# Rework of the kernel's tail: last expert block kept in the quarter-ordered column layout, a shorter Newton step, regrouped final norms, and reordered output stores

A Trainium2 kernel in raw Bass, reviewed for correctness before it was run.

## The reference

~~~python
import math
import jax
import jax.numpy as jnp
from jax import lax
import numpy as np
D_MODEL = 1024
BATCH = 1
SEQ = 1024
DEPTH = 1
DEC_BATCH = 1
DEC_SEQ = 32
PAST_LEN = 2048
CHUNK = 64
D_MIX = D_MODEL
D_MLSTM = D_MIX // 2
N_MLSTM_HEADS = 4
DH = D_MLSTM // N_MLSTM_HEADS
D_POOL = D_MIX - D_MLSTM
POOL_WINDOWS = (2, 4, 8, 16)
N_POOL_GROUPS = len(POOL_WINDOWS)
D_POOL_GROUP = D_POOL // N_POOL_GROUPS
POOL_STATE = max(POOL_WINDOWS) - 1
D_IN = 4 * D_MLSTM + 2 * N_MLSTM_HEADS + D_POOL
N_EXPERT_GROUPS = 4
EXPERTS_PER_GROUP = 4
N_EXPERTS = N_EXPERT_GROUPS * EXPERTS_PER_GROUP
TOP_K_INNER = 2
D_EXPERT = 512
EPS = 1e-6
M_INIT = -1e30
kernel_name = "hymba_mlstm_multipool_hiermoe_stream_step"
def rmsnorm(x, g):
    xf = x.astype(jnp.float32)
    r = lax.rsqrt(jnp.mean(xf * xf, axis=-1, keepdims=True) + EPS)
    return (xf * r).astype(x.dtype) * g
def mlstm_chunk_step(carry, inp):
    C, n, m = carry
    q, k, v, gi, lf = inp
    L = q.shape[2]
    b = jnp.cumsum(lf, axis=-1)
    causal = jnp.tril(jnp.ones((L, L), dtype=bool))
    log_d = jnp.where(causal, b[..., :, None] - b[..., None, :] + gi[..., None, :], -jnp.inf)
    log_inter = b + m[..., None]
    m_t = jnp.maximum(log_inter, jnp.max(log_d, axis=-1))
    d = jnp.exp(log_d - m_t[..., None])
    inter = jnp.exp(log_inter - m_t)
    s = jnp.einsum('bhtd,bhsd->bhts', q, k) * d
    num = inter[..., None] * jnp.einsum('bhtd,bhdv->bhtv', q, C) + jnp.einsum('bhts,bhsv->bhtv', s, v)
    den = inter * jnp.einsum('bhtd,bhd->bht', q, n) + jnp.sum(s, axis=-1)
    h = num / jnp.maximum(jnp.abs(den), jnp.exp(-m_t))[..., None]
    m_new = m_t[..., -1]
    w_s = jnp.exp(b[..., -1:] - b + gi - m_new[..., None])
    decay = jnp.exp(b[..., -1] + m - m_new)
    C_new = decay[..., None, None] * C + jnp.einsum('bhs,bhsd,bhsv->bhdv', w_s, k, v)
    n_new = decay[..., None] * n + jnp.einsum('bhs,bhsd->bhd', w_s, k)
    return (C_new, n_new, m_new), h
def mlstm_run(q, k, v, gi, lf, C, n, m):
    L = q.shape[2]
    if L <= CHUNK:
        (C, n, m), h = mlstm_chunk_step((C, n, m), (q, k, v, gi, lf))
        return h, C, n, m
    def to_chunks(a):
        a = a.reshape(a.shape[0], a.shape[1], L // CHUNK, CHUNK, *a.shape[3:])
        return jnp.moveaxis(a, 2, 0)
    (C, n, m), hs = lax.scan(mlstm_chunk_step, (C, n, m),
                             (to_chunks(q), to_chunks(k), to_chunks(v), to_chunks(gi), to_chunks(lf)))
    h = jnp.moveaxis(hs, 0, 2).reshape(q.shape)
    return h, C, n, m
def pool_mix(u, buf, pos0, pool_w, pool_scale):
    B, L, _ = u.shape
    full = jnp.concatenate([buf.astype(u.dtype), u], axis=1)
    uf = full.astype(jnp.float32)
    cs = jnp.concatenate([jnp.zeros((B, 1, D_POOL), jnp.float32), jnp.cumsum(uf, axis=1)], axis=1)
    pos = pos0 + jnp.arange(L)
    outs = []
    for g, w in enumerate(POOL_WINDOWS):
        sl = slice(g * D_POOL_GROUP, (g + 1) * D_POOL_GROUP)
        s = cs[:, POOL_STATE + 1:POOL_STATE + 1 + L, sl] - cs[:, POOL_STATE + 1 - w:POOL_STATE + 1 - w + L, sl]
        cnt = jnp.minimum(pos + 1, w).astype(jnp.float32)
        dlt = s / cnt[None, :, None] - uf[:, POOL_STATE:, sl]
        outs.append(jnp.einsum('bld,de->ble', dlt, pool_w[g].astype(jnp.float32)))
    out = jnp.concatenate(outs, axis=-1) * pool_scale.astype(jnp.float32)
    return out.astype(u.dtype), full[:, -POOL_STATE:, :]
def hier_moe(x, w_rg, b_rg, w_re, b_re, w_gate, w_up, w_down):
    B, L, _ = x.shape
    pg = jax.nn.softmax(jnp.einsum('bld,dg->blg', x, w_rg).astype(jnp.float32) + b_rg, axis=-1)
    pg_top, g_idx = lax.top_k(pg, 1)
    le = (jnp.einsum('bld,de->ble', x, w_re).astype(jnp.float32) + b_re).reshape(B, L, N_EXPERT_GROUPS, EXPERTS_PER_GROUP)
    le = jnp.take_along_axis(le, g_idx[..., None], axis=-2)[..., 0, :]
    pe = jax.nn.softmax(le, axis=-1)
    pv, pi = lax.top_k(pe, TOP_K_INNER)
    pv = pv / jnp.sum(pv, axis=-1, keepdims=True)
    inner = jnp.einsum('blk,blke->ble', pv, jax.nn.one_hot(pi, EXPERTS_PER_GROUP, dtype=jnp.float32))
    gates = (pg_top[..., None] * jax.nn.one_hot(g_idx[..., 0], N_EXPERT_GROUPS, dtype=jnp.float32)[..., None]
             * inner[..., None, :]).reshape(B, L, N_EXPERTS).astype(x.dtype)
    y = jnp.zeros_like(x)
    for e in range(N_EXPERTS):
        hid = jax.nn.silu(x @ w_gate[e]) * (x @ w_up[e])
        y = y + gates[..., e:e + 1] * (hid @ w_down[e])
    return y
def trunk_layer(x, C, n, m, buf, pos0, norm1_g, w_in, b_gates, mh_norm_g, pool_w, pool_scale, w_out,
                norm2_g, w_rg, b_rg, w_re, b_re, w_gate, w_up, w_down):
    B, L, _ = x.shape
    H = N_MLSTM_HEADS
    h = rmsnorm(x, norm1_g)
    p = h @ w_in
    def heads(a):
        return a.reshape(B, L, H, DH).transpose(0, 2, 1, 3).astype(jnp.float32)
    q = heads(p[..., 0:D_MLSTM])
    k = heads(p[..., D_MLSTM:2 * D_MLSTM]) * (DH ** -0.5)
    v = heads(p[..., 2 * D_MLSTM:3 * D_MLSTM])
    o = p[..., 3 * D_MLSTM:4 * D_MLSTM].astype(jnp.float32)
    bg = b_gates.astype(jnp.float32)
    gi = (p[..., 4 * D_MLSTM:4 * D_MLSTM + H].astype(jnp.float32) + bg[:H]).transpose(0, 2, 1)
    lf = jax.nn.log_sigmoid(p[..., 4 * D_MLSTM + H:4 * D_MLSTM + 2 * H].astype(jnp.float32) + bg[H:]).transpose(0, 2, 1)
    u = p[..., 4 * D_MLSTM + 2 * H:]
    hm, C, n, m = mlstm_run(q, k, v, gi, lf, C, n, m)
    hm = hm * lax.rsqrt(jnp.mean(hm * hm, axis=-1, keepdims=True) + EPS)
    hm = hm.transpose(0, 2, 1, 3).reshape(B, L, D_MLSTM) * mh_norm_g.astype(jnp.float32) * jax.nn.sigmoid(o)
    hp, buf = pool_mix(u, buf, pos0, pool_w, pool_scale)
    mix = jnp.concatenate([hm.astype(x.dtype), hp], axis=-1)
    x = x + mix @ w_out
    x = x + hier_moe(rmsnorm(x, norm2_g), w_rg, b_rg, w_re, b_re, w_gate, w_up, w_down)
    return x, C, n, m, buf
def setup_inputs(seed: int = 0) -> dict:
    key = jax.random.key(seed)
    ks = jax.random.split(key, 24)
    f32 = jnp.float32
    H = N_MLSTM_HEADS
    def nrm(k, shape, scale):
        return jax.random.normal(k, shape, f32) * scale
    b_gates = jnp.concatenate([nrm(ks[8], (DEPTH, H), 0.1),
                               jnp.linspace(3.0, 6.0, H, dtype=f32)[None, :] + nrm(ks[9], (DEPTH, H), 0.1)], axis=-1)
    return {
        'x_prompt': nrm(ks[0], (BATCH, SEQ, D_MODEL), 1.0),
        'x_sample': nrm(ks[1], (DEC_BATCH, DEC_SEQ, D_MODEL), 1.0),
        'state_mlstm_C': nrm(ks[2], (DEPTH, DEC_BATCH, H, DH, DH), 0.05),
        'state_mlstm_n': nrm(ks[3], (DEPTH, DEC_BATCH, H, DH), 0.05),
        'state_mlstm_m': nrm(ks[4], (DEPTH, DEC_BATCH, H), 1.0),
        'cache_pool': nrm(ks[5], (DEPTH, DEC_BATCH, POOL_STATE, D_POOL), 1.0),
        'norm1_g': 1.0 + nrm(ks[6], (DEPTH, D_MODEL), 0.02),
        'w_in': nrm(ks[7], (DEPTH, D_MODEL, D_IN), D_MODEL ** -0.5),
        'b_gates': b_gates,
        'mh_norm_g': 1.0 + nrm(ks[10], (DEPTH, D_MLSTM), 0.02),
        'pool_w': nrm(ks[11], (DEPTH, N_POOL_GROUPS, D_POOL_GROUP, D_POOL_GROUP), D_POOL_GROUP ** -0.5),
        'pool_scale': 1.0 + nrm(ks[12], (DEPTH, D_POOL), 0.1),
        'w_out': nrm(ks[13], (DEPTH, D_MIX, D_MODEL), D_MIX ** -0.5),
        'norm2_g': 1.0 + nrm(ks[14], (DEPTH, D_MODEL), 0.02),
        'w_router_group': nrm(ks[15], (DEPTH, D_MODEL, N_EXPERT_GROUPS), D_MODEL ** -0.5),
        'b_router_group': nrm(ks[16], (DEPTH, N_EXPERT_GROUPS), 0.01),
        'w_router_expert': nrm(ks[17], (DEPTH, D_MODEL, N_EXPERTS), D_MODEL ** -0.5),
        'b_router_expert': nrm(ks[18], (DEPTH, N_EXPERTS), 0.01),
        'w_gate': nrm(ks[19], (DEPTH, N_EXPERTS, D_MODEL, D_EXPERT), D_MODEL ** -0.5),
        'w_up': nrm(ks[20], (DEPTH, N_EXPERTS, D_MODEL, D_EXPERT), D_MODEL ** -0.5),
        'w_down': nrm(ks[21], (DEPTH, N_EXPERTS, D_EXPERT, D_MODEL), D_EXPERT ** -0.5),
        'norm_f_g': 1.0 + nrm(ks[22], (D_MODEL,), 0.02),
    }
def reference(x_prompt, x_sample, state_mlstm_C, state_mlstm_n, state_mlstm_m, cache_pool,
              norm1_g, w_in, b_gates, mh_norm_g, pool_w, pool_scale, w_out, norm2_g,
              w_router_group, b_router_group, w_router_expert, b_router_expert,
              w_gate, w_up, w_down, norm_f_g):
    B = x_prompt.shape[0]
    H = N_MLSTM_HEADS
    xp, xs = x_prompt, x_sample
    Cp_l, np_l, mp_l, bp_l = [], [], [], []
    Cs_l, ns_l, ms_l, bs_l = [], [], [], []
    for l in range(DEPTH):
        lw = (norm1_g[l], w_in[l], b_gates[l], mh_norm_g[l], pool_w[l], pool_scale[l], w_out[l], norm2_g[l],
              w_router_group[l], b_router_group[l], w_router_expert[l], b_router_expert[l],
              w_gate[l], w_up[l], w_down[l])
        C0 = jnp.zeros((B, H, DH, DH), jnp.float32)
        n0 = jnp.zeros((B, H, DH), jnp.float32)
        m0 = jnp.full((B, H), M_INIT, jnp.float32)
        buf0 = jnp.zeros((B, POOL_STATE, D_POOL), xp.dtype)
        xp, Cp, np_, mp, bp = trunk_layer(xp, C0, n0, m0, buf0, 0, *lw)
        xs, Cs, ns, ms, bs = trunk_layer(xs, state_mlstm_C[l].astype(jnp.float32), state_mlstm_n[l].astype(jnp.float32),
                                         state_mlstm_m[l].astype(jnp.float32), cache_pool[l], PAST_LEN, *lw)
        Cp_l.append(Cp); np_l.append(np_); mp_l.append(mp); bp_l.append(bp)
        Cs_l.append(Cs); ns_l.append(ns); ms_l.append(ms); bs_l.append(bs)
    y_prompt = rmsnorm(xp, norm_f_g)
    y_sample = rmsnorm(xs, norm_f_g)
    return (y_prompt, y_sample,
            jnp.stack(Cp_l), jnp.stack(np_l), jnp.stack(mp_l), jnp.stack(bp_l),
            jnp.stack(Cs_l), jnp.stack(ns_l), jnp.stack(ms_l), jnp.stack(bs_l))
_drawn_inputs = setup_inputs
def setup_inputs(seed=0):
    import zlib
    import numpy as np
    out = dict(_drawn_inputs(seed))
    spreads = {}
    factors = {'mh_norm_g': 3.517,
     'b_router_group': 5.02,
     'b_router_expert': 25.015,
     'norm_f_g': 8.017,
     'norm2_g': 3.296}
    for name, (base, spread) in spreads.items():
        noise = np.random.default_rng([zlib.crc32(name.encode()), seed]).standard_normal(out[name].shape)
        drawn = base * np.exp(spread * noise) if base else spread * noise
        out[name] = jnp.asarray(drawn.astype(out[name].dtype))
    for name, factor in factors.items():
        out[name] = (out[name] * factor).astype(out[name].dtype)
    return out
~~~

## The kernel before

This version passed the check below.

Parts that the change does not touch are left out, as marked.

~~~python
import concourse.bass as bass
from concourse import mybir
from contextlib import ExitStack
def hymba_step(nc, x_prompt, x_sample, state_C, state_n, state_m, cache_pool, norm1_g, w_in, b_gates,
               mh_norm_g, pool_w, pool_scale, w_out, norm2_g, w_rg, b_rg, w_re, b_re,
               w_gate, w_up, w_down, norm_f_g,
               y_prompt, y_sample, C_prompt, n_prompt, m_prompt, pool_prompt,
               C_sample, n_sample, m_sample, pool_sample):
    F32, I32, U32 = mybir.dt.float32, mybir.dt.int32, mybir.dt.uint32
    ALU, ACT, AX = mybir.AluOpType, mybir.ActivationFunctionType, mybir.AxisListType
    P = 128
    D = x_prompt.shape[2]
    SEQ, DEC = x_prompt.shape[1], x_sample.shape[1]
    H, DH = state_C.shape[2], state_C.shape[3]
    DM = H * DH
    NG, GW = pool_w.shape[1], pool_w.shape[2]
    HIST = cache_pool.shape[2]
    DIN = w_in.shape[2]
    NE, FE = w_gate.shape[1], w_gate.shape[3]
    EG = w_rg.shape[2]
    EPG = NE // EG
    EPS = 1e-6
    M_INIT = -1e30
    KD = D // P
    KF = FE // P
    NT = SEQ // P + 1
    LAST = NT - 1
    DECP = 1
    TILE = [0, NT - 1] + list(range(1, NT - 1))
    ROWS = [DEC if t == DECP else P for t in range(NT)]
    START = [TILE[t] * P for t in range(NT)]
    PAIR = P + DEC
    TOK = SEQ + DEC
    V1 = DH + 1
    Q0, K0, V0, O0, G0, U0 = 0, DM, 2 * DM, 3 * DM, 4 * DM, 4 * DM + 2 * H
    NP, RP, NQ = 5, 30, 4
    BLOCK = NP * RP
    PIECE = D // NQ
    MAXB = -(-TOK // BLOCK)
    CAP = MAXB * BLOCK
    SLOTS = ((30, 1), (30, 1), (26, 6), (27, 2), (28, 2), (30, 2))
    NS = sum(n for _, n in SLOTS)
    SIZES = [NP * r for r, n in SLOTS for _ in range(n)] + [BLOCK] * (NE - NS)
    NB = 2 * NE + 1
    assert NB >= NE + max((2 * TOK - m * min(SIZES)) // BLOCK + m for m in range(NE + 1))
    assert CAP >= min(SIZES) + -(-(TOK - min(SIZES)) // BLOCK) * BLOCK
    TABLE = -(-(NE * CAP + 32 * NP) // P) * P
    NR = EG + NE
    YB = ((5, 0, 3), (6, 3, 6), (7, 6, 8))
    GB = (2, 3, 4, 0)
    KH, FH = KD // 2, KF // 2
    ids_d = nc.dram_tensor("ids_d", [TABLE, 2], F32).ap()
    h2_d = nc.dram_tensor("h2_d", [TOK + 1, D], F32).ap()
    ab_d = nc.dram_tensor("ab_d", [2, H, P], F32).ap()
    z_d = nc.dram_tensor("z_d", [TOK + 1, D], F32).ap()
    z_q = z_d.rearrange("t (q d) -> (t q) d", q=NQ)
    ctx = ExitStack()
    with ctx:
        def sb(name, shape, dt=F32):
            return ctx.enter_context(nc.sbuf_tensor(name, shape, dt))
        def sem(name):
            return ctx.enter_context(nc.semaphore(name))
# ... lines 63 to 65 left out
        wu = win[:, KD * FE:2 * KD * FE].rearrange("p (k f) -> p k f", k=KD)
        wd = win[:, 2 * KD * FE:2 * KD * FE + KF * D].rearrange("p (k d) -> p k d", k=KF)
        wout = sb("wout", [P, KD, D])
        xbuf = sb("xbuf", [P, 4, D])
# ... lines 70 to 126 left out
        HM = sb("HM", [P, P])
# ... lines 128 to 132 left out
        slotf = sb("slotf", [P, 2, NT])
        fs = sb("fs", [P, 5, NT + 2])
        idraw = sb("idraw", [P, NP, 2])[:, :, :]
        idt = sb("idt", [P, NP], I32)[:, :]
# ... lines 137 to 142 left out
        RS = sorted(set(r for r, _ in SLOTS))
# ... lines 144 to 146 left out
        NEAR = 4096.0
# ... lines 148 to 155 left out
        tabi = sb("tabi", [1, 2 * (NB + 1) + 2], I32)
        off = 2 * KD * FE + KF * D
        xg = wout[:, 0:2, :].rearrange("p a b -> p (a b)")[:, 0:NP * PIECE].rearrange("p (a d) -> p a d", a=NP)
        xgT = wout[:, 2:4, :].rearrange("p a b -> p (a b)")[:, 0:KD * NP * 32].rearrange(
            "p (k a i) -> p k a i", k=KD, a=NP)
        yrow = wout[:, 4:6, :].rearrange("p a b -> p (a b)")[:, 0:NP * PIECE].rearrange("p (a d) -> p a d", a=NP)
        hid = win[:, off:off + KF * BLOCK].rearrange("p (k n) -> p k n", k=KF)
        off += KF * BLOCK
        sgl = win[:, off:off + 2 * BLOCK].rearrange("p (k n) -> p k n", k=2)
        off += 2 * BLOCK
# ... lines 166 to 168 left out
        off += NP
        fid = win[:, off:off + 4].rearrange("p (a n) -> p a n", n=2)
        off += 4
        fcol = win[:, off:off + 4].rearrange("p (a n) -> p a n", n=2)
# ... lines 173 to 177 left out
        PICKED = (LAST - 1, LAST)
        xp = [win[:, (15 + i) * D:(16 + i) * D].rearrange("p (k f) -> p k f", k=KD) for i in range(2)]
        xg1 = win[:, 17 * D:17 * D + NP * PIECE].rearrange("p (a d) -> p a d", a=NP)
        pick = [win[:, 19 * D + i * BLOCK:19 * D + (i + 1) * BLOCK].rearrange("p (a i) -> p a i", a=NP) for i in range(2)]
        PICKB = ((2, 0, 3), (3, 3, 6), (0, 6, 8))
        yb = [win[:, t * D:(t + 1) * D] for t in range(NT)]
        fb = [win[:, (15 + i) * D:(16 + i) * D] for i in range(2)]
        fy = [win[:, (17 + i) * D:(18 + i) * D] for i in range(2)]
        scrap = win[:, 19 * D:20 * D]
        FROWS = ((NP - 1) * RP, RP)
        FBANK = ((5, 6), (7, 1))
        nfg = wout[:, 6, :]
        GROUPS = (range(0, 2), range(2, 3), range(3, 5), range(5, NT))
        xa = [xn[:, :], xn2[:, :]] + [m[:, :, :].rearrange("p k t -> p (k t)")[:, 0:D] for m in (hT, h2T, mixT)]
        xa += [xbuf[:, t % 4, :] for t in range(NT - 4, NT)]
        B = [ctx.enter_context(nc.psum_tensor(f"bank{i}", [P, 512], F32)) for i in range(8)]
        def bank(i, rows, a, b):
            return B[i][0:rows, 0:a * b].rearrange("p (a b) -> p a b", a=a)
        x_in = [sem(f"x_in{i}") for i in range(4)]
        names = ["win_v", "win_o", "win_q", "win_k", "win_gu", "wout_in", "g1_in", "ident_ready", "small_in", "late_in", "ids_zeroed", "h2_filled",
                 "consts", "pool_step", "act_step", "dve_step",
                 "rs0", "xn_ready", "xT_done", "hT_ready", "v_done", "v_ready", "o_done", "eo_ready",
# ... lines 200 to 204 left out
                 "u_ready", "dlt_ready", "pm_done", "mixb_ready", "out0_done", "out_done", "x1_ready", "rs20",
                 "xn2_ready", "x1_stored", "h2_stored", "h2T_done", "h2T_ready", "lo_done", "lgT_ready", "lg_done",
                 "lo_read", "rexp_in", "rexp", "route_ready", "rank_done", "rank_read", "slot_ready",
                 "scat0", "scat1", "hist_done", "hist_ready", "ul_ready", "ulT_done", "ul_out", "nT_done", "nT_out",
                 "stores", "table_ready"]
        S = {n: sem(n) for n in names}
        gathered = sem("gathered")
        first = [sem(f"first{c}") for c in range(NP)]
        z_rows = [sem(f"z_rows{t}") for t in range(NT)]
        y_out, y_last = sem("y_out"), sem("y_last")
        last_done, base_in = sem("last_done"), sem("base_in")
        base_ready = sem("base_ready")
        mixed, fs1, fo_ready = sem("mixed"), sem("fs1"), sem("fo_ready")
        rolled, y_gated, added = sem("rolled"), sem("y_gated"), sem("added")
        fid_in, f_step = sem("fid_in"), sem("f_step")
        xp_ready, pick_ready, picked = sem("xp_ready"), sem("pick_ready"), sem("picked")
        turned, base_scaled = sem("turned"), sem("base_scaled")
        w_loaded = [sem(f"w_loaded{c}") for c in range(6)]
        ids_in, carried = sem("ids_in"), sem("carried")
        xt_raw, gx_ready = sem("xt_raw"), sem("gx_ready")
        gu_half, gu_done = sem("gu_half"), sem("gu_done")
        silu_ready, hid_ready, d0_used = sem("silu_ready"), sem("hid_ready"), sem("d0_used")
        dn_done, y_ready = sem("dn_done"), sem("y_ready")
        fs0, yo_ready, nf_in = sem("fs0"), sem("yo_ready"), sem("nf_in")
        def hT_of(t, k):
            return hT[:, k, P:PAIR] if t == DECP else hT[:, k, 0:P]
# ... lines 231 to 235 left out
        PAIRED = ((4, 0), (6, 1), (2, 5))
        def pair_of(which, t, n):
            b3, b1 = PAIRED[which]
            c0, c1 = (P, PAIR) if t == DECP else (0, P)
            return (B[b3][:, 0:3 * PAIR].rearrange("p (a b) -> p a b", a=3)[:, :, c0:c1] if n == 0
                    else B[b1][:, 0:PAIR].rearrange("p (a b) -> p a b", a=1)[:, :, c0:c1])
        def turn_a(t):
            return 2 + t % 2
# ... lines 244 to 249 left out
        OG = (DM + 2 * H) // 2
# ... lines 251 to 255 left out
        SMALL, LATE = 6, 8
        @block.sync
        def _(sp):
# ... lines 259 to 267 left out
            sp.dma_start(win_v[:, :, U0:DIN], w_src[:, :, U0:DIN]).then_inc(S["win_gu"], 16)
            def small(dst, src):
                sp.dma_start(dst, src, allow_slow_non_contiguous=True).then_inc(S["small_in"], 16)
            small(bgt[:, :], b_gates[0:1, :].broadcast_to([P, 2 * H]))
            small(mhg[:, :], mh_norm_g[0:1, :].broadcast_to([P, DM]))
# ... lines 273 to 276 left out
            load_x(2)
            def late(dst, src):
                sp.dma_start(dst, src, allow_slow_non_contiguous=True).then_inc(S["late_in"], 16)
            late(psc[:, :], pool_scale[0, :].rearrange("(k p) -> p k", p=P))
            late(g2[:, :], norm2_g[0, :].rearrange("(k p) -> p k", p=P))
# ... lines 282 to 290 left out
            for rows in (h2_d, z_d):
                sp.dma_start(rows[TOK, :].rearrange("(p n) -> p n", p=P), wr[:, 0, NR:NR + D // P]).then_inc(S["ids_zeroed"], 16)
            load_x(3)
            def load_gate_up(e, half):
# ... lines 295 to 304 left out
            def spread_a(t):
                R = ROWS[t]
# ... lines 307 to 313 left out
            for t in range(NT):
                R = ROWS[t]
# ... lines 316 to 356 left out
            after(sp, "stores", 16 * 8)
            sp.dma_start(nfg, norm_f_g.rearrange("(a d) -> a d", a=1).broadcast_to([P, D])).then_inc(nf_in, 16)
            sp.wait_ge(added, 16 * NP * (sooner + 2))
            for t in range(NT):
# ... lines 361 to 363 left out
        def _(pool):
# ... lines 365 to 406 left out
            def pool_mean(t):
                R = ROWS[t]
# ... lines 409 to 432 left out
            def causal(t):
                R = ROWS[t]
# ... lines 435 to 437 left out
            def scatter(t):
                R = ROWS[t]
# ... lines 440 to 446 left out
            h2_q = h2_d.rearrange("t (q d) -> (t q) d", q=NQ)
            def gather_tokens(to, dst=xg):
                for c in range(NP):
                    g.indirect_dma_start(out=dst[:, c, :], out_offset=None, in_=h2_q,
# ... lines 451 to 486 left out
            def scatter_rows():
                for c in range(NP):
                    g.indirect_dma_start(out=z_q, out_offset=bass.IndirectOffsetOnAxis(ap=idp[:, c:c + 1].bitcast(U32), axis=0),
                                         in_=yrow[:, c, :], in_offset=None, compute_op=ALU.add,
                                         bounds_check=NQ * TOK - 1, oob_is_err=False).then_inc(added, 16)
            def add_block(k, r, n, first=False):
                if not first:
# ... lines 494 to 533 left out
            fetch_block(3, 6)
            after(pool, "x1_stored", 16 * NQ * NT)
            def turn(k, r, first=False):
                load_ids(row_of(k + 3))
# ... lines 538 to 540 left out
            k0 = 2
            for c, (r, count) in enumerate(SLOTS[1:]):
                end = sooner + 1 if c == len(SLOTS) - 2 else k0 + count
                with pool.Fori(k0, end) as k:
# ... lines 545 to 549 left out
            for a in range(NP):
                i, at = (0, a * RP) if a < NP - 1 else (1, 0)
                pool.dma_start(fid[at:at + RP, i, :], pieces[a]).then_inc(fid_in, 16)
            pool.wait_ge(carried, 7 * sooner + 13)
            add_block(sooner + 2, RP, 7 * sooner + 13)
            pool.wait_ge(fid_in, 16 * NP)
            f = [0]
            def flink(ins):
                f[0] += 1
                ins.then_inc(f_step, 1)
                pool.wait_ge(f_step, f[0])
            flink(g.tensor_scalar(fcol[:, :, 0], fid[:, :, 0], 1.0 / NQ, None, ALU.mult))
            flink(g.tensor_scalar(fcol[:, :, 1], fcol[:, :, 0], float(SEQ), float(4 * SEQ), ALU.is_lt, ALU.mult))
            flink(g.tensor_tensor(fcol[:, :, 1], fcol[:, :, 1], fcol[:, :, 0], ALU.add))
            flink(g.tensor_scalar(fcol[:, :, 1], fcol[:, :, 1], -float(SEQ), None, ALU.add))
            flink(g.tensor_copy(frow, fcol))
            pool.wait_ge(added, 16 * NP * (sooner + 2))
            carry_wait()
            for i, n in enumerate(FROWS):
                g.indirect_dma_start(out=fb[i][0:n, :], out_offset=None, in_=z_d, in_offset=bass.IndirectOffsetOnAxis(
                    ap=frow[0:n, i, 0:1].bitcast(U32), axis=0)).then_inc(base_in, 16)
            for t in range(NT):
                R = ROWS[t]
                pool.wait_ge(yo_ready, t + 1)
                dst = y_prompt[0, START[t]:START[t] + R, :] if t != DECP else y_sample[0, :, :]
                pool.dma_start(dst, yb[t][0:R, :]).then_inc(y_out, 16)
            pool.wait_ge(y_out, 16 * NT)
            for at, i in enumerate((1, 0)):
                n = FROWS[i]
                pool.wait_ge(fo_ready, at + 1)
                stand(2 + i)
                for c, (dst, rows) in enumerate(((y_prompt[0], SEQ), (y_sample[0], DEC))):
                    g.indirect_dma_start(out=dst, out_offset=bass.IndirectOffsetOnAxis(
                        ap=frow[0:n, i, c:c + 1].bitcast(U32), axis=0), in_=fy[i][0:n, :], in_offset=None,
                        bounds_check=rows - 1, oob_is_err=False).then_inc(y_last, 16)
            pool.wait_ge(y_last, 16 * 4)
        @block.scalar
        def _(act):
            step = [0]
            def link(ins):
                step[0] += 1
                ins.then_inc(S["act_step"], 1)
                act.wait_ge(S["act_step"], step[0])
            a = nc.scalar
            def rsqrt_start(src, rows, c, n, scale, done):
                link(a.activation(sm[0:rows, c:c + n], src, ACT.Ln, bias=epst[0:rows, :], scale=scale))
                a.activation(sm[0:rows, c + n:c + 2 * n], sm[0:rows, c:c + n], ACT.Exp, scale=-0.5).then_inc(S[done], 1)
            def norm_in(t):
                R = ROWS[t]
                act.wait_ge(x_in[t % 4], 16 * (t // 4 + 1))
                after(act, "xn_ready", t)
                after(act, "xT_done", t)
                link(a.activation(xn[0:R, :], xbuf[0:R, t % 4, :], ACT.Square, accum_out=sm[0:R, 0:1]))
                rsqrt_start(sm[0:R, 0:1], R, 1, 1, 1.0 / D, "rs0")
            def v_out(t):
                R, b = ROWS[t], t % 2
                after(act, "v_done", t + 1)
                if t == DECP:
                    for h in range(H):
                        last = a.activation(vaug[0:R, b, h, 0:DH], B[turn_a(t)][R * h:R * h + R, 0:DH], ACT.Copy)
                    last.then_inc(S["v_ready"], 1)
                    return
                a.activation(vaug[0:R, b, :, 0:DH], bank(turn_a(t), R, H, DH), ACT.Copy).then_inc(S["v_ready"], 1)
            def o_out(t):
                R, b = ROWS[t], t % 2
# ... lines 615 to 624 left out
            def decay_matrix(t):
                R = ROWS[t]
# ... lines 627 to 631 left out
            def route_exps(t):
                R = ROWS[t]
                after(act, "rexp_in", t + 1)
                a.activation(rt[0:R, 24:28], rt[0:R, 20:24], ACT.Exp, accum_out=rt[0:R, 28:29])
                a.activation(rt[0:R, 30:31], rt[0:R, 29:30], ACT.Exp).then_inc(S["rexp"], 1)
            def q_k_pair():
# ... lines 638 to 644 left out
            def u_pair():
                after(act, "u_done", 2)
                for t in (0, DECP):
                    R, b = ROWS[t], t % 2
                    a.activation(ubuf[:, b, 0:3, HIST:HIST + R], pair_of(2, t, 0), ACT.Copy)
                    a.activation(ubuf[:, b, 3:4, HIST:HIST + R], pair_of(2, t, 1), ACT.Copy).then_inc(S["u_ready"], 1)
            def q_k(t):
                R, b = ROWS[t], t % 2
                after(act, "q_done", t + 1)
                a.activation(qT[:, b, :, 0:R], bank(turn_a(t), P, H, R), ACT.Copy).then_inc(S["q_ready"], 1)
                after(act, "k_done", t + 1)
                a.activation(kT[:, b, :, 0:R], bank(turn_b(t), P, H, R), ACT.Copy, scale=DH ** -0.5).then_inc(S["k_ready"], 1)
            def gates_u(t):
                R, b = ROWS[t], t % 2
# ... lines 659 to 668 left out
                after(act, "dlt_ready", t)
                a.activation(ubuf[:, b, :, HIST:HIST + R], bank(turn_a(t), P, NG, R), ACT.Copy).then_inc(S["u_ready"], 1)
            def head_norm(t):
                R = ROWS[t]
# ... lines 673 to 676 left out
            def head_exps(t):
                R = ROWS[t]
# ... lines 679 to 684 left out
            def mix_a(t):
                R = ROWS[t]
                after(act, "hmt2_done", t + 1)
                a.activation(mixT[:, 0:H, 0:R], bank(4, P, H, R), ACT.Copy).then_inc(S["mixa_ready"], 1)
            def norm_2(t):
                R = ROWS[t]
# ... lines 691 to 703 left out
            for i in range(NT + 2):
# ... lines 705 to 728 left out
                if DECP < i < NT:
                    q_k(i)
                if i < NT and i != 1:
                    gates_u(i)
                if 1 <= i <= NT:
# ... lines 734 to 740 left out
            for n in range(2):
                last = a.activation(uout[:, n, :], B[4 + n][0:HIST, :], ACT.Copy)
            last.then_inc(S["ul_out"], 1)
            after(act, "nT_done", 1)
            a.activation(gt[:, :, :], B[6][0:H, 0:2 * P].rearrange("p (a b) -> p a b", a=2), ACT.Copy
                         ).then_inc(S["nT_out"], 1)
            after(act, "state_ready", NT)
# ... lines 748 to 751 left out
            after(act, "nT_out", 1)
            for n, no in enumerate((n_prompt, n_sample)):
                act.dma_start(no[0, 0], gt[:, n, :]).then_inc(S["stores"], 16)
            after(act, "ul_out", 1)
# ... lines 756 to 758 left out
            def expert(j, r):
                n = NP * r
                for f in range(KF):
                    act.wait_ge(gu_done, 4 * j + (f + 1))
                    act.wait_ge(hid_ready, 4 * j + max(f - 1, 0))
                    a.activation(sgl[:, f % 2, 0:n], B[GB[f]][:, 0:n], ACT.Silu).then_inc(silu_ready, 1)
            j0 = 1
            for r, count in SLOTS:
                with act.Fori(j0, j0 + count) as j:
                    expert(j, r)
                j0 += count
            after(act, "table_ready", 1)
            nblocks = act.value_load(tabi[0:1, 2 * (NB + 1):2 * (NB + 1) + 1], min_val=NE, max_val=NB)
            with act.Fori(NS + 1, nblocks + 1) as j:
                expert(j, RP)
            act.preload_act_table_set("natural_log_exp_and_others")
            def natural(x, rows):
                return x[0:rows, :].rearrange("p (m q i) -> p q m i", m=KD, q=NQ)
            def quarters(x, rows):
                return x[0:rows, :].rearrange("p (q m i) -> p q m i", m=KD, q=NQ)
            for n, group in enumerate(GROUPS):
                c0, c1 = group[0], group[-1] + 1
                for t in group:
                    R = ROWS[t]
                    act.wait_ge(z_rows[t], 16)
                    link(a.activation(scrap[0:R, :], xa[t][0:R, :], ACT.Square, accum_out=fs[0:R, 0, t:t + 1]))
                link(a.activation(fs[:, 1, c0:c1], fs[:, 0, c0:c1], ACT.Ln, bias=epst[:, :], scale=1.0 / D))
                a.activation(fs[:, 2, c0:c1], fs[:, 1, c0:c1], ACT.Exp, scale=-0.5).then_inc(fs0, 1)
                if n == 2:
                    act.wait_ge(base_in, 16 * 2)
                    for i, rows in enumerate(FROWS):
                        a.activation(natural(fy[i], rows), quarters(fb[i], rows), ACT.Copy).then_inc(base_ready, 1)
            for at, i in enumerate((1, 0)):
                n = FROWS[i]
                act.wait_ge(mixed, at + 1)
                link(a.activation(scrap[0:n, :], fy[i][0:n, :], ACT.Square, accum_out=fs[0:n, 0, NT + i:NT + i + 1]))
            link(a.activation(fs[:, 1, NT:NT + 2], fs[:, 0, NT:NT + 2], ACT.Ln, bias=epst[:, :], scale=1.0 / D))
            a.activation(fs[:, 2, NT:NT + 2], fs[:, 1, NT:NT + 2], ACT.Exp, scale=-0.5).then_inc(fs1, 1)
        @block.vector
        def _(dve):
            step = [0]
            def link(ins):
                step[0] += 1
                ins.then_inc(S["dve_step"], 1)
                dve.wait_ge(S["dve_step"], step[0])
            v = nc.vector
            def wide(x, shape):
                return x.unsqueeze(2).broadcast_to(shape)
            def newton(rows, ss, y0, c, n, scale):
                t1, t2 = sm[0:rows, c:c + n], sm[0:rows, c + n:c + 2 * n]
                link(v.tensor_scalar(t1, ss, scale, EPS, ALU.mult, ALU.add))
                link(v.tensor_tensor(t2, y0, y0, ALU.mult))
                link(v.tensor_tensor(t2, t2, t1, ALU.mult))
                link(v.tensor_scalar(t2, t2, -0.5, 1.5, ALU.mult, ALU.add))
                link(v.tensor_tensor(t1, t2, y0, ALU.mult))
                return t1
            def norm_x(t):
                R = ROWS[t]
# ... lines 817 to 820 left out
            def h_evac(t):
                R = ROWS[t]
# ... lines 823 to 830 left out
            def h2_evac(t):
                R = ROWS[t]
# ... lines 833 to 854 left out
            def mix_start(t):
                R = ROWS[t]
# ... lines 857 to 867 left out
            def decayed(t):
                R = ROWS[t]
# ... lines 870 to 872 left out
            def partial_logits(t):
                R = ROWS[t]
                after(dve, "lo_done", t + 1)
                v.tensor_copy(lgT[:, 0:R], B[7][:, 0:R]).then_inc(S["lgT_ready"], 1)
            def logits(t):
                R = ROWS[t]
# ... lines 879 to 882 left out
            def routing(t):
                R = ROWS[t]
# ... lines 885 to 902 left out
            def picks_of(t):
                R = ROWS[t]
# ... lines 905 to 910 left out
            def gaps(t):
                R = ROWS[t]
# ... lines 913 to 918 left out
            def shares(t):
                R = ROWS[t]
# ... lines 921 to 948 left out
            def places(t):
                R = ROWS[t]
# ... lines 951 to 967 left out
            def numerators(t):
                R = ROWS[t]
# ... lines 970 to 986 left out
            def gate_logs(t):
                R = ROWS[t]
# ... lines 989 to 1004 left out
            def gate_read(t):
                R = ROWS[t]
# ... lines 1007 to 1052 left out
            def mix_b(t):
                R = ROWS[t]
# ... lines 1055 to 1058 left out
            def residual(t):
                R = ROWS[t]
# ... lines 1061 to 1075 left out
            def rms_x1(t):
                R = ROWS[t]
# ... lines 1078 to 1193 left out
            NJ = NB + 1
# ... lines 1195 to 1245 left out
            def y_window(b, n, r):
                at = B[b][:, 0:n * NP * r]
                return bass.AP(at.tensor, at.offset, [list(at.ap[0]), [NP * r, n], [r, NP], [1, 32]])
            for signal, credit in ((hid_ready, 4), (y_ready, 3)):
                dve.sem_inc(signal, credit)
            def products(j, r):
                n = NP * r
                for f in range(KF):
                    dve.wait_ge(silu_ready, 4 * j + (f + 1))
                    v.tensor_tensor(hid[:, f, 0:n], B[GB[f]][:, n:2 * n], sgl[:, f % 2, 0:n], ALU.mult).then_inc(hid_ready, 1)
            def results(j, r, n_added):
                if n_added is not None:
                    dve.wait_ge(added, 16 * NP * n_added)
                for n, (b, m0, m1) in enumerate(YB):
                    dve.wait_ge(dn_done, 3 * j + (n + 1))
                    v.transpose(yrow[:, :, 32 * m0:32 * m1].rearrange("p a (m i) -> p m a i", i=32),
# ... lines 1262 to 1281 left out
                j0 += count
            with dve.Fori(NS + 1, nblocks) as j:
                gather_turn(j)
                products(j, RP)
                gather_scale(j)
                results(j, RP, j - 1)
                gate_rows(j)
            def rstd(c0, c1):
                y0, t1, t2 = fs[:, 2, c0:c1], fs[:, 3, c0:c1], fs[:, 4, c0:c1]
                link(v.tensor_scalar(t1, fs[:, 0, c0:c1], 1.0 / D, EPS, ALU.mult, ALU.add))
                link(v.tensor_tensor(t2, y0, y0, ALU.mult))
                link(v.tensor_tensor(t2, t2, t1, ALU.mult))
                link(v.tensor_scalar(t2, t2, -0.5, 1.5, ALU.mult, ALU.add))
                link(v.tensor_tensor(t1, t2, y0, ALU.mult))
            def normed(dst, src, R, c):
                for q in range(NQ):
                    dq, wq = (x.rearrange("p (m q i) -> p m q i", m=KD, q=NQ)[:, :, q, :] for x in (dst[0:R, :], nfg[0:R, :]))
                    sq = src[0:R, q * PIECE:(q + 1) * PIECE].rearrange("p (m i) -> p m i", m=KD)
                    out = v.scalar_tensor_tensor(out=dq, in0=sq, scalar=fs[0:R, 3, c:c + 1], in1=wq, op0=ALU.mult, op1=ALU.mult)
                return out
            def norms(n):
                dve.wait_ge(fs0, n + 1)
                rstd(GROUPS[n][0], GROUPS[n][-1] + 1)
            def outputs(n):
                for t in GROUPS[n]:
                    normed(yb[t], xa[t], ROWS[t], t).then_inc(yo_ready, 1)
            def add_last(i, c, n_done):
                n, cols = FROWS[i], slice(c * (D // 2), (c + 1) * (D // 2))
                dve.wait_ge(last_done, n_done)
                return v.scalar_tensor_tensor(out=fy[i][0:n, cols], in0=B[FBANK[i][c]][0:n, :], scalar=fid[0:n, i, 1:2],
                                              in1=fy[i][0:n, cols], op0=ALU.mult, op1=ALU.add)
            products(nblocks, RP)
            dve.wait_ge(nf_in, 16)
            norms(0)
            outputs(0)
            norms(1)
            outputs(1)
            norms(2)
            outputs(2)
            dve.wait_ge(base_ready, 2)
            add_last(1, 0, 1)
            add_last(1, 1, 1).then_inc(mixed, 1)
            norms(3)
            add_last(0, 0, 2)
            add_last(0, 1, 3).then_inc(mixed, 1)
            outputs(3)
            dve.wait_ge(fs1, 1)
            rstd(NT, NT + 2)
            for i in (1, 0):
                n = FROWS[i]
                v.scalar_tensor_tensor(out=fy[i][0:n, :], in0=fy[i][0:n, :], scalar=fs[0:n, 3, NT + i:NT + i + 1],
                                       in1=nfg[0:n, :], op0=ALU.mult, op1=ALU.mult).then_inc(fo_ready, 1)
        @block.tensor
        def _(pe):
            def mm(out, lhsT, rhs, first=True, last=True):
                return nc.tensor.matmul(out, lhsT, rhs, start=first, stop=last)
            def transposed(b, src, rows, name, n=4, sems=S):
                for k in range(n):
                    ins = nc.tensor.transpose(bank(b, P, n, rows)[:, k], src[:, k * P:(k + 1) * P], ident[0:rows, 0:rows])
                if name:
                    ins.then_inc(S[name], 1)
            def x_transposes(t):
                R = ROWS[t]
# ... lines 1345 to 1355 left out
            def h2_transposes(t):
                R = ROWS[t]
# ... lines 1358 to 1365 left out
            def four_by(b, t, k, c, w):
                R = ROWS[t]
                for h in range(H):
                    last = mm(B[b][R * h:R * h + R, 0:w], hT_of(t, k), win_v[:, k, c + h * w:c + h * w + w],
                              k == 0, k == KD - 1)
                return last
            def values(t, part=range(KD)):
                R = ROWS[t]
                for k in part:
                    if t == DECP:
                        last = four_by(turn_a(t), t, k, V0, DH)
                    else:
                        last = mm(B[turn_a(t)][0:R, 0:DM], hT_of(t, k), win_v[:, k, V0:V0 + DM], k == 0, k == KD - 1)
                if part[-1] == KD - 1:
                    last.then_inc(S["v_done"], 1)
            def o_and_gates(t):
                R = ROWS[t]
# ... lines 1383 to 1387 left out
                for k in range(KD):
                    mm(B[turn_b(t)][0:R, 0:OG], hT_of(t, k), win_v[:, k, O0:O0 + OG], k == 0, k == KD - 1)
                if t >= 2:
                    after(pe, "mixa_ready", t - 1)
# ... lines 1392 to 1394 left out
            def cols_by(b, t, c, name, part=range(4)):
                R = ROWS[t]
# ... lines 1397 to 1408 left out
            def mix_start(t):
# ... lines 1410 to 1422 left out
                after(pe, "mixb_ready", t)
                mm(B[0][:, 0:H], ones[0:H, :], dec4[:, :]).then_inc(S["dec_done"], 1)
                after(pe, "hist_ready", 1)
                after(pe, "k_ready", t + 1)
# ... lines 1427 to 1459 left out
            def gate_transposes(t):
                R = ROWS[t]
# ... lines 1462 to 1467 left out
            def pool_mix(t):
                R = ROWS[t]
# ... lines 1470 to 1483 left out
            def out_of_pool(t, i):
                R = ROWS[t]
# ... lines 1486 to 1502 left out
            def head_transposes(t):
                R = ROWS[t]
# ... lines 1505 to 1509 left out
            def out_of_heads(t):
                R = ROWS[t]
# ... lines 1512 to 1516 left out
            def router(t):
                R = ROWS[t]
# ... lines 1519 to 1526 left out
            def router_sums(t):
                R = ROWS[t]
                after(pe, "lgT_ready", t + 1)
                mm(B[7][0:R, P:P + NR], lgT[:, 0:R], stk[:, :]).then_inc(S["lg_done"], 1)
            def ranks(t):
                R = ROWS[t]
                after(pe, "route_ready", t + 1)
                after(pe, "hmt_ready", min(t + 2, NT))
                mm(B[7][0:R, 0:NE], ustrict[0:R, 0:R], oh[0:R, t, 2, :])
                mm(B[7][:, NE:2 * NE], ones[0:R, :], oh[0:R, t, 2, :]).then_inc(S["rank_done"], 1)
            def first_picks(t):
                i = t - PICKED[0]
# ... lines 1539 to 1673 left out
            after(pe, "rank_read", NT)
            mm(B[7][:, 2 * BLOCK:2 * BLOCK + 2], ident[:, :], ident[:, 0:2])
            for signal, credit in ((gu_half, 1), (gu_done, 4), (dn_done, 3), (d0_used, 1)):
                pe.sem_inc(signal, credit)
            def gate_up(j, r, first=False):
                N = NP * r
                pe.wait_ge(gx_ready, KH if first else KD + j - 1)
                for half in range(2):
                    for f in range(KF):
                        if first and half == 0 and f in (1, 3):
                            pe.wait_ge(gx_ready, PICKB[f // 2 + 1][2])
                        for n, w in enumerate((wg, wu)):
                            if f == 0:
                                pe.wait_ge(w_loaded[2 * half + n], 16 * j)
                            for k in range(half * KH, (half + 1) * KH):
                                last = mm(B[GB[f]][:, n * N:(n + 1) * N].rearrange("p (a i) -> p a i", a=NP),
                                          w[:, k, f * P:(f + 1) * P], xgT[:, k, :, 0:r], n == 0 and k == 0,
                                          n == 1 and k == KD - 1)
                        if half == 1:
                            last.then_inc(gu_done, 1)
# ... lines 1694 to 1696 left out
            def expert(j, r, first=False):
                N = NP * r
                gate_up(j, r, first)
                for half in range(2):
                    pe.wait_ge(hid_ready, 4 * j + FH * (half + 1))
                    pe.wait_ge(w_loaded[4 + half], 16 * j)
                    for n, (b, m0, m1) in enumerate(YB):
                        for m in range(m0, m1):
                            for k in range(half * FH, (half + 1) * FH):
                                last = mm(B[b][:, (m - m0) * N:(m - m0 + 1) * N], wd[:, k, m * P:(m + 1) * P],
                                          hid[:, k, 0:N], m == m0 and k == 0, m == m1 - 1 and k == KF - 1)
                        if half == 1:
                            last.then_inc(dn_done, 1)
                    if half == 0:
                        last.then_inc(d0_used, 1)
            PE_ONLY, HEAD = [mybir.EngineType.PE], {mybir.EngineType.PE: 0}
# ... lines 1713 to 1717 left out
                j0 += count
            after(pe, "table_ready", 1)
            nblocks = pe.value_load(tabi[0:1, 2 * (NB + 1):2 * (NB + 1) + 1], min_val=NE, max_val=NB)
            with nc.Fori(NS + 1, nblocks, engines=PE_ONLY, head_slot=HEAD) as j:
                expert(j, RP)
            gate_up(nblocks, RP)
            def by_token(i, c, ks):
                n, at = FROWS[i], (0 if i == 0 else FROWS[0])
                for k in ks:
                    out = mm(B[FBANK[i][c]][0:n, :], hid[:, k, at:at + n], wd[:, k, c * (D // 2):(c + 1) * (D // 2)],
                             k == 0, k == KF - 1)
                return out
            for half in range(2):
                pe.wait_ge(hid_ready, 4 * nblocks + FH * (half + 1))
                pe.wait_ge(w_loaded[4 + half], 16 * nblocks)
                for c in range(2):
                    last = by_token(1, c, range(half * FH, (half + 1) * FH))
            last.then_inc(last_done, 1)
            for c in range(2):
                by_token(0, c, range(KF)).then_inc(last_done, 1)
_INS = ['x_prompt', 'x_sample', 'state_mlstm_C', 'state_mlstm_n', 'state_mlstm_m', 'cache_pool', 'norm1_g', 'w_in',
        'b_gates', 'mh_norm_g', 'pool_w', 'pool_scale', 'w_out', 'norm2_g', 'w_router_group', 'b_router_group',
        'w_router_expert', 'b_router_expert', 'w_gate', 'w_up', 'w_down', 'norm_f_g']
def kernel(**inputs):
# ... lines 1742 to 1747 left out
    for name in _INS:
        a = _np.ascontiguousarray(inputs[name])
        arrays[f"in_{name}"] = a
        args.append(nc.dram_tensor(f"in_{name}", a.shape, _mybir.dt.from_np(a.dtype), kind="ExternalInput").ap())
# ... lines 1752 to 1757 left out
    for i, shape in enumerate(shapes):
        args.append(nc.dram_tensor(f"out_{i}", shape, _mybir.dt.float32, kind="ExternalOutput").ap())
# ... lines 1760 to 1763 left out
~~~

## The change

The change shortens the end of the kernel. The last block's down projection now reads `wd` with permuted columns, so its result lands in the same quarter order as the rows gathered from `z_d`. ScalarE therefore no longer copies `fb` into natural order; VectorE adds in place in `fb`, and `normed` restores natural order on the way to `fy`. The Newton refinement in `rstd` falls from five instructions to three, the last group of norms is split in two, and the sample output gets its own store semaphore so that its scatter need not wait for the prompt stores.

~~~diff
--- before.py
+++ after.py
@@ -47,9 +47,9 @@
     TABLE = -(-(NE * CAP + 32 * NP) // P) * P
     NR = EG + NE
     YB = ((5, 0, 3), (6, 3, 6), (7, 6, 8))
     GB = (2, 3, 4, 0)
-    KH, FH = KD // 2, KF // 2
+    KH, FH, QH = KD // 2, KF // 2, NQ // 2
     ids_d = nc.dram_tensor("ids_d", [TABLE, 2], F32).ap()
     h2_d = nc.dram_tensor("h2_d", [TOK + 1, D], F32).ap()
     ab_d = nc.dram_tensor("ab_d", [2, H, P], F32).ap()
     z_d = nc.dram_tensor("z_d", [TOK + 1, D], F32).ap()
@@ -186,9 +186,9 @@
         scrap = win[:, 19 * D:20 * D]
         FROWS = ((NP - 1) * RP, RP)
         FBANK = ((5, 6), (7, 1))
         nfg = wout[:, 6, :]
-        GROUPS = (range(0, 2), range(2, 3), range(3, 5), range(5, NT))
+        GROUPS = (range(0, 2), range(2, 3), range(3, 5), range(5, NT - 2), range(NT - 2, NT))
         xa = [xn[:, :], xn2[:, :]] + [m[:, :, :].rearrange("p k t -> p (k t)")[:, 0:D] for m in (hT, h2T, mixT)]
         xa += [xbuf[:, t % 4, :] for t in range(NT - 4, NT)]
         B = [ctx.enter_context(nc.psum_tensor(f"bank{i}", [P, 512], F32)) for i in range(8)]
         def bank(i, rows, a, b):
@@ -210,11 +210,10 @@
         S = {n: sem(n) for n in names}
         gathered = sem("gathered")
         first = [sem(f"first{c}") for c in range(NP)]
         z_rows = [sem(f"z_rows{t}") for t in range(NT)]
-        y_out, y_last = sem("y_out"), sem("y_last")
+        y_out, ys_out, y_last = sem("y_out"), sem("ys_out"), sem("y_last")
         last_done, base_in = sem("last_done"), sem("base_in")
-        base_ready = sem("base_ready")
         mixed, fs1, fo_ready = sem("mixed"), sem("fs1"), sem("fo_ready")
         rolled, y_gated, added = sem("rolled"), sem("y_gated"), sem("added")
         fid_in, f_step = sem("fid_in"), sem("f_step")
         xp_ready, pick_ready, picked = sem("xp_ready"), sem("pick_ready"), sem("picked")
@@ -571,15 +570,17 @@
             for t in range(NT):
                 R = ROWS[t]
                 pool.wait_ge(yo_ready, t + 1)
                 dst = y_prompt[0, START[t]:START[t] + R, :] if t != DECP else y_sample[0, :, :]
-                pool.dma_start(dst, yb[t][0:R, :]).then_inc(y_out, 16)
-            pool.wait_ge(y_out, 16 * NT)
+                pool.dma_start(dst, yb[t][0:R, :]).then_inc(ys_out if t == DECP else y_out, 16)
+            pool.wait_ge(ys_out, 16)
             for at, i in enumerate((1, 0)):
                 n = FROWS[i]
                 pool.wait_ge(fo_ready, at + 1)
                 stand(2 + i)
-                for c, (dst, rows) in enumerate(((y_prompt[0], SEQ), (y_sample[0], DEC))):
+                for c, dst, rows in ((1, y_sample[0], DEC), (0, y_prompt[0], SEQ)):
+                    if at == 0 and c == 0:
+                        pool.wait_ge(y_out, 16 * (NT - 1))
                     g.indirect_dma_start(out=dst, out_offset=bass.IndirectOffsetOnAxis(
                         ap=frow[0:n, i, c:c + 1].bitcast(U32), axis=0), in_=fy[i][0:n, :], in_offset=None,
                         bounds_check=rows - 1, oob_is_err=False).then_inc(y_last, 16)
             pool.wait_ge(y_last, 16 * 4)
@@ -771,28 +772,20 @@
             nblocks = act.value_load(tabi[0:1, 2 * (NB + 1):2 * (NB + 1) + 1], min_val=NE, max_val=NB)
             with act.Fori(NS + 1, nblocks + 1) as j:
                 expert(j, RP)
             act.preload_act_table_set("natural_log_exp_and_others")
-            def natural(x, rows):
-                return x[0:rows, :].rearrange("p (m q i) -> p q m i", m=KD, q=NQ)
-            def quarters(x, rows):
-                return x[0:rows, :].rearrange("p (q m i) -> p q m i", m=KD, q=NQ)
             for n, group in enumerate(GROUPS):
                 c0, c1 = group[0], group[-1] + 1
                 for t in group:
                     R = ROWS[t]
                     act.wait_ge(z_rows[t], 16)
                     link(a.activation(scrap[0:R, :], xa[t][0:R, :], ACT.Square, accum_out=fs[0:R, 0, t:t + 1]))
                 link(a.activation(fs[:, 1, c0:c1], fs[:, 0, c0:c1], ACT.Ln, bias=epst[:, :], scale=1.0 / D))
                 a.activation(fs[:, 2, c0:c1], fs[:, 1, c0:c1], ACT.Exp, scale=-0.5).then_inc(fs0, 1)
-                if n == 2:
-                    act.wait_ge(base_in, 16 * 2)
-                    for i, rows in enumerate(FROWS):
-                        a.activation(natural(fy[i], rows), quarters(fb[i], rows), ACT.Copy).then_inc(base_ready, 1)
             for at, i in enumerate((1, 0)):
                 n = FROWS[i]
                 act.wait_ge(mixed, at + 1)
-                link(a.activation(scrap[0:n, :], fy[i][0:n, :], ACT.Square, accum_out=fs[0:n, 0, NT + i:NT + i + 1]))
+                link(a.activation(scrap[0:n, :], fb[i][0:n, :], ACT.Square, accum_out=fs[0:n, 0, NT + i:NT + i + 1]))
             link(a.activation(fs[:, 1, NT:NT + 2], fs[:, 0, NT:NT + 2], ACT.Ln, bias=epst[:, :], scale=1.0 / D))
             a.activation(fs[:, 2, NT:NT + 2], fs[:, 1, NT:NT + 2], ACT.Exp, scale=-0.5).then_inc(fs1, 1)
         @block.vector
         def _(dve):
@@ -1287,13 +1280,11 @@
                 results(j, RP, j - 1)
                 gate_rows(j)
             def rstd(c0, c1):
                 y0, t1, t2 = fs[:, 2, c0:c1], fs[:, 3, c0:c1], fs[:, 4, c0:c1]
-                link(v.tensor_scalar(t1, fs[:, 0, c0:c1], 1.0 / D, EPS, ALU.mult, ALU.add))
-                link(v.tensor_tensor(t2, y0, y0, ALU.mult))
-                link(v.tensor_tensor(t2, t2, t1, ALU.mult))
-                link(v.tensor_scalar(t2, t2, -0.5, 1.5, ALU.mult, ALU.add))
-                link(v.tensor_tensor(t1, t2, y0, ALU.mult))
+                link(v.scalar_tensor_tensor(out=t1, in0=fs[:, 0, c0:c1], scalar=D * EPS, in1=y0, op0=ALU.add, op1=ALU.mult))
+                link(v.scalar_tensor_tensor(out=t2, in0=t1, scalar=-0.5 / D, in1=y0, op0=ALU.mult, op1=ALU.mult))
+                link(v.scalar_tensor_tensor(out=t1, in0=t2, scalar=1.5, in1=y0, op0=ALU.add, op1=ALU.mult))
             def normed(dst, src, R, c):
                 for q in range(NQ):
                     dq, wq = (x.rearrange("p (m q i) -> p m q i", m=KD, q=NQ)[:, :, q, :] for x in (dst[0:R, :], nfg[0:R, :]))
                     sq = src[0:R, q * PIECE:(q + 1) * PIECE].rearrange("p (m i) -> p m i", m=KD)
@@ -1307,31 +1298,31 @@
                     normed(yb[t], xa[t], ROWS[t], t).then_inc(yo_ready, 1)
             def add_last(i, c, n_done):
                 n, cols = FROWS[i], slice(c * (D // 2), (c + 1) * (D // 2))
                 dve.wait_ge(last_done, n_done)
-                return v.scalar_tensor_tensor(out=fy[i][0:n, cols], in0=B[FBANK[i][c]][0:n, :], scalar=fid[0:n, i, 1:2],
-                                              in1=fy[i][0:n, cols], op0=ALU.mult, op1=ALU.add)
+                return v.scalar_tensor_tensor(out=fb[i][0:n, cols], in0=B[FBANK[i][c]][0:n, :], scalar=fid[0:n, i, 1:2],
+                                              in1=fb[i][0:n, cols], op0=ALU.mult, op1=ALU.add)
             products(nblocks, RP)
             dve.wait_ge(nf_in, 16)
             norms(0)
             outputs(0)
             norms(1)
             outputs(1)
             norms(2)
             outputs(2)
-            dve.wait_ge(base_ready, 2)
+            dve.wait_ge(base_in, 16 * 2)
             add_last(1, 0, 1)
             add_last(1, 1, 1).then_inc(mixed, 1)
-            norms(3)
             add_last(0, 0, 2)
             add_last(0, 1, 3).then_inc(mixed, 1)
+            norms(3)
             outputs(3)
+            norms(4)
+            outputs(4)
             dve.wait_ge(fs1, 1)
             rstd(NT, NT + 2)
             for i in (1, 0):
-                n = FROWS[i]
-                v.scalar_tensor_tensor(out=fy[i][0:n, :], in0=fy[i][0:n, :], scalar=fs[0:n, 3, NT + i:NT + i + 1],
-                                       in1=nfg[0:n, :], op0=ALU.mult, op1=ALU.mult).then_inc(fo_ready, 1)
+                normed(fy[i], fb[i], FROWS[i], NT + i).then_inc(fo_ready, 1)
         @block.tensor
         def _(pe):
             def mm(out, lhsT, rhs, first=True, last=True):
                 return nc.tensor.matmul(out, lhsT, rhs, start=first, stop=last)
@@ -1723,9 +1714,10 @@
             gate_up(nblocks, RP)
             def by_token(i, c, ks):
                 n, at = FROWS[i], (0 if i == 0 else FROWS[0])
                 for k in ks:
-                    out = mm(B[FBANK[i][c]][0:n, :], hid[:, k, at:at + n], wd[:, k, c * (D // 2):(c + 1) * (D // 2)],
+                    cols = wd[:, k, :].rearrange("p (m q i) -> p q m i", m=KD, q=NQ)[:, QH * c:QH * (c + 1)]
+                    out = mm(B[FBANK[i][c]][0:n, :].rearrange("p (q m i) -> p q m i", q=QH, m=KD), hid[:, k, at:at + n], cols,
                              k == 0, k == KF - 1)
                 return out
             for half in range(2):
                 pe.wait_ge(hid_ready, 4 * nblocks + FH * (half + 1))
~~~

## The check

The check is the build for the chip, then a run in the instruction-level simulator with its race detector on. The run must end, and the outputs must be finite and agree with the reference within bounds. The ways it can end:

A. it passes
B. a data race: two accesses to the same memory (SBUF, PSUM or DRAM) that nothing orders, a PSUM bank conflict among them
C. a semaphore race: a wait that different increments can meet, or an increment or clear that is not ordered with a wait and can change what the wait sees
D. deadlock or hang: instructions wait on each other for ever, whether the build finds the cycle, the simulator stops, or the run times out
E. NaN or inf turns up in an output or on the way
F. wrong values: finite, but they differ from the reference by more than the check allows
G. a read of memory that was never written or still holds another tile's data, or an access out of bounds
H. the build refuses the kernel: no space, an operand or instruction that the hardware rules do not allow, or a check of the builder such as low-precision accumulation
I. the chip stops the program with an error

## The review, before the run

**Column layout, the central risk.** `z_d` rows are in (q m i) order, with q=4, m=8, i=32. The deleted copy `natural(fy) <- quarters(fb)` and the unchanged `normed` both show this.
- `by_token` now takes `wd[:, k, :].rearrange("p (m q i) -> p q m i")[:, QH * c:QH * (c + 1)]`, of shape [128, 2, 8, 32] with steps 32, 128 and 1. Bank column j = q'·256 + m·32 + i therefore holds natural column m·128 + (2c+q')·32 + i.
- `add_last` adds it to `fb` columns c·512 + j, which is quarter 2c+q' at m·32+i. These agree.
- `normed(fy[i], fb[i], FROWS[i], NT + i)` writes natural order and multiplies by the matching `nfg` slice. The sum of squares does not depend on column order.

**Operand forms.** The moving operand has three free dimensions and 512 columns. The output is contiguous and fills one bank exactly. The Trainium skill's TensorE page gives a DoubleRow condition on `n_elem[2]`, so the operand pattern has a third element dimension. The other form in the change's added lines is an immediate `scalar` in `scalar_tensor_tensor`. These two forms rest on the builder and deserve the least trust.

**PSUM.** Group i=1 uses banks 7 and 1, and i=0 uses banks 5 and 6. VectorE reads 7 and 1 after `last_done` ≥ 1, bank 5 after 2, and bank 6 after 3. While PE fills bank 6, VectorE reads at most bank 5. Start and stop flags are unchanged, and the groups interleaved over the two halves sit in separate banks.

**`fb`.**
- Two indirect DMAs write it, and VectorE now waits for both itself with `dve.wait_ge(base_in, 16 * 2)`.
- Pool waited on `fid_in` before issuing them, so `fid` is also ordered before `add_last`.
- ScalarE squares `fb` only after `mixed`. VectorE reads it again only after `fs1`, so its own read after write passes through a semaphore chain.

**`fy`.** Its first writer is now `normed`, and every column of rows 0:n is written before `fo_ready`. The older tenant `xg1` was read far earlier by VectorE's own transposes in `first_turn`; VectorE waited for those with `dve.wait_ge(xt_raw, NP)`.

**`yb` over weights.** `wd` begins at 8·D, so `yb[8]` covers `wd[:, 0, :]`. Tile 8 is written in `outputs(4)`, after `add_last(0, 1, 3)` has waited for every `by_token` matmul. `yb[0..7]` cover only the gate and up weights, which are finished once `products(nblocks, RP)` has run.

**Counts.**
- `GROUPS` now covers 0–1, 2, 3–4, 5–6 and 7–8. ScalarE raises `fs0` five times, and `norms(0..4)` wait for 1 to 5.
- `yo_ready` reaches 9 in tile order, as Pool expects.
- `mixed` and `fo_ready` each reach 2. `fs1` is raised once.
- `ys_out` gets one DMA and is waited on at 16. `y_out` gets eight and is waited on at 128. `y_last` still gets four.

**Output stores.** The y_sample scatter follows `pool.wait_ge(ys_out, 16)`. The first y_prompt scatter follows `pool.wait_ge(y_out, 16 * (NT - 1))`, and the second follows it in Pool's program order. The new tuple keeps c=1 with y_sample and c=0 with y_prompt, so `frow[..., c:c + 1]` still selects the right index column. The two scatters into one output had no mutual wait before either; they carry distinct tokens.

**Deadlock.** ScalarE's five groups need only the `z_rows` loads. VectorE needs `base_in`, which Pool issues before its store loop, and `last_done` from PE. Pool then waits for VectorE. There is no cycle.

**Numerics.** The new `rstd` gives t1=(ss+D·eps)·y0, then t2=−0.5/D·t1·y0, then (t2+1.5)·y0. This is the same Newton step. Each instruction is linked, so reads after writes are ordered. Unused partitions of `fs` are read exactly as before.

**Leftover names.** `base_ready`, `natural` and `quarters` lose all their visible users. `QH` is new and equals 2.

Chances: A 89%, B 3%, C 1%, D 1%, E 1%, F 2%, G 1%, H 2%, I 0%.

Forecast: A.

## The result

The version passed the check. It also gave the right result on a Trainium2 chip.

## Which parts matter

Each of these was run through the same check:

- the change without its part at lines 214 to 576 (from `y_out, y_last = sem("y_out"), sem("y_last")`) of the kernel before: passed the check

## Why

The version passed, and the chip agreed. The places below carry the most risk.

**Column order of the last block.** Rows gathered into `fb` hold D in (q m i) order, with q=4, m=8 and i=32. `by_token` now streams `wd[:, k, :].rearrange("p (m q i) -> p q m i", m=KD, q=NQ)[:, QH * c:QH * (c + 1)]`.
- With `QH` = 2, bank c holds quarters 2c and 2c+1, which is 2·256 = 512 columns, one full bank.
- `add_last` uses `cols` from c·512, the start of quarter 2c, so both operands name the same natural columns.
- `normed` then writes each quarter of the data to its natural columns and reads `nfg`, which is in natural order, at the same columns.
- If the old half slice of natural columns had been kept, most products would have been added to another column's base (64 of the 1024 columns have the same place in both orders). The result would be finite and wrong (not run).

**The switch from `fy` to `fb`.** Every use before the final norm had to move: both operands of `add_last`, the ScalarE square and the source of `normed`. `fy` is now first written by `normed`, after `fs1`. A square left on `fy` would read bytes not yet written for this purpose, partly under the older `xg1` (not run).

**Order on `fb`.** The deleted `base_ready` carried the DMA's completion through ScalarE. `dve.wait_ge(base_in, 16 * 2)` replaces it directly, and 32 is the full count of the two gathers. VectorE's later reread passes through `mixed`, ScalarE and `fs1`.

**Reuse of weight bytes.** `wd` starts at 8·D, so `yb[8]` lies on `wd[:, 0, :]`. `outputs(4)` writes it after `add_last(0, 1, 3)`, whose wait needs `last_done` = 3, the last down-projection matmul. Had tile 8's output moved ahead of that call, it would race with PE (not run).

**Stores and scatters.** The rows in `fy` must land after the stores of `yb` to the same output.
- `ys_out` receives one DMA, for `DECP` = 1, and is waited on at 16.
- `y_out` receives eight and is waited on at 16·8 = 128 before the first y_prompt scatter. The second scatter follows in Pool's program order.
- One shared semaphore waited on at 32 would not mean "tiles 0 and 1": the Trainium skill's DMA page explains that partial increments of later transfers can fill such a count.
- The indices are written out as `(1, y_sample[0], DEC), (0, y_prompt[0], SEQ)`. Reversing the pair under the old `enumerate` would have exchanged the index columns of `frow` (not run).

**Counts.** Five groups raise `fs0` five times, and `norms(0)` to `norms(4)` wait for 1 to 5. `yo_ready` still reaches 9 in tile order, which Pool's loop requires.

**Newton step.** The three instructions give (1.5 − 0.5·(ss/D + EPS)·y0²)·y0, as the five did. The factor `-0.5 / D` balances the sum that is no longer divided by D. With plain −0.5 the correction would be about 1024 times too large (not run).

**What the runs settle.** The change without its part at lines 214 to 576, which includes the split of the store semaphore, also passed. The other parts therefore do not need that split; the scatter loop's new order starts at line 581, outside the part, and stayed in that run. That run does not test the remaining parts one by one. No run shows the effect on speed, and `carry_wait()` and `stand()` are defined in lines left out.

## On a chip

For stores and scatters to one output, the Trainium skill's DMA page says that nothing orders transfers across the DMA engines short of a full completion count. The code waits for the full 16 on `ys_out` and 128 on `y_out` before the overlapping scatters, and the reported Trainium2 run gave the right result; one right run does not exclude a rare timing.

## The review in hindsight

The forecast was right. The deciding step was the column count: "Bank column j = q'·256 + m·32 + i therefore holds natural column m·128 + (2c+q')·32 + i", matched against the columns of `add_last` and against `normed`. The second was placing `yb[8]` on `wd[:, 0, :]` and finding `add_last(0, 1, 3)` ahead of `outputs(4)`.

The review put its least trust in the moving operand with three free dimensions and in the immediate `scalar` of `scalar_tensor_tensor`. The build and both runs accepted them. Its argument for the first, drawn from a DoubleRow condition, was weak support; calling the place doubtful was the honest part.

One link was passed over. `add_last(1, 0, 1)` raises no semaphore, and only the last of the four instructions in `normed` raises `fo_ready`. Both rely on VectorE finishing its instructions in order. The version before already relied on this in `add_last` and in `outputs`, so the pass of that version supported it.

## What to carry to other kernels

When a layout conversion is deleted, write the column formula for every producer and consumer of the buffer and check that they agree with numbers, including the weight vector multiplied at the end. When an engine is taken out of a chain, find the wait that now carries what its semaphore carried, and check the full count. When one output's stores get their own semaphore, count the transfers on each semaphore and check that every overlapping write still waits for the full count of the transfers it overlaps, because a partial DMA count does not say which transfer has landed.
